# Transformer layer: latent attention, convolution branch and product-key expert retrieval

A Trainium2 kernel in Tile, and a series of changes to it. Each change is traced through the code, then its result is given.

The kernel processes 512 tokens as two groups of two 128-token tiles: queries, attention with a subtracted row maximum, a gated merge with a convolution branch, and a product-key expert layer. In `route`, `choose` takes the best 16 keys per head with `top16` on the vector engine and turns them into expert indices. The first group fetches expert rows by indirect DMA: `gathers` lists the units, and `beside` hands them out on a credit count while the second group's attention, merge, routing and dense pass are traced. The second group scatters its gates and runs all experts as split-precision matmuls in `dense`. Tile orders conflicting accesses from the order of the code and gives tiles their slots from pools such as `k4`, which has 14.

## The inputs

The reference program's inputs, by name, type and shape:

~~~text
x: float32 [1, 512, 1024]
c: float32 [1, 1024]
ctx: float32 [1, 256, 1024]
c_ctx: float32 [1024]
w_mod: float32 [1, 1024, 6144]
b_mod: float32 [1, 6144]
norm1_g: float32 [1, 1024]
norm2_g: float32 [1, 1024]
w_in: float32 [1, 1024, 4512]
q_norm_g: float32 [1, 256]
w_uq: float32 [1, 256, 1536]
kv_norm_g: float32 [1, 128]
w_ukv: float32 [1, 128, 2048]
w_o_mla: float32 [1, 1024, 1024]
conv_w: float32 [1, 31, 1024]
conv_b: float32 [1, 1024]
conv_ln_g: float32 [1, 1024]
conv_ln_b: float32 [1, 1024]
w_pw: float32 [1, 1024, 1024]
w_out: float32 [1, 1024, 1024]
w_pq: float32 [1, 1024, 2048]
sub_keys: float32 [1, 8, 2, 128, 128]
u_experts: float32 [1, 16384, 1024]
v_experts: float32 [1, 16384, 1024]
final_g: float32 [1024]
~~~

## The kernel

This version passes the check below. Parts that the changes do not touch are left out, as marked.

~~~python
from contextlib import ExitStack
import numpy as np
import concourse.bass as bass
import concourse.tile as tile
from concourse import mybir
from concourse._compat import with_exitstack
F32 = mybir.dt.float32
BF16 = mybir.dt.bfloat16
F32R = mybir.dt.float32r
I32 = mybir.dt.int32
U32 = mybir.dt.uint32
AF = mybir.ActivationFunctionType
ALU = mybir.AluOpType
AX = mybir.AxisListType
PSUM = bass.MemoryType.PSUM
P = 128
D = 1024
KC = 8
SEQ = 512
CTX = 256
NKV = SEQ + CTX
NT = SEQ // P
NH = 16
NOPE = 64
ROPE = 32
HD = NOPE + ROPE
QR = 256
KVR = 128
W = 31
HALF = W // 2
PH = 8
TOPK = 16
NSLOT = PH * TOPK
EPS = 1e-6
SCALE = HD ** -0.5
NEG = -3.0e38
NCAND = 3 * TOPK + (TOPK - 3) * 4
RAW, PARTS, GPB, PTB, DPARTS = 3, 6, 6, 2, 4
RATE = dict(attn=3.5, first=0.01, merge=6, out=2, route=6, scatter=0.4, dense=4.1)
GP = 1
PSTEP, MODSTEP = 4, 2
PIECES, POFF = 1, 1
QPOS = (0, 0, 0)
GATES, GOFF, GSTEP = 4, 3, 6
LATE, N0, NU = 6, 0, 48
GROUPS = [[0, 1], [2, 3]]
GT = 2 * P
TB = 16
CB = 8
KEPT = (12,)
@with_exitstack
def tile_layer(ctx, tc, a, out):
    nc = tc.nc
    te, ve, se, ge, sy = nc.tensor, nc.vector, nc.scalar, nc.gpsimd, nc.sync
    consts = ctx.enter_context(tc.tile_pool(name="consts", bufs=1))
    dram = ctx.enter_context(tc.tile_pool(name="dram", bufs=1, space=bass.MemoryType.DRAM))
    wp = ctx.enter_context(tc.tile_pool(name="wp", bufs=1))
    k4 = ctx.enter_context(tc.tile_pool(name="k4", bufs=14))
    sp = ctx.enter_context(tc.tile_pool(name="sp", bufs=1))
    early = ctx.enter_context(ExitStack())
    ep = early.enter_context(tc.tile_pool(name="ep", bufs=1, side="right"))
    psA = ctx.enter_context(tc.tile_pool(name="psA", bufs=2, space=PSUM))
    psB = ctx.enter_context(tc.tile_pool(name="psB", bufs=2, space=PSUM))
    psV = ctx.enter_context(tc.tile_pool(name="psV", bufs=1, space=PSUM))
    def ps2():
        return psA.tile([P, 1024], F32, name="ps2")
    def ps1():
        return psB.tile([P, 512], F32, name="ps1")
    def big(name, dt=F32):
        return k4.tile([P, D], dt, name=name, tag="k4")
    turn = {"split": False, "w": -1}
    def wtile(name):
        turn["w"] = 0 if turn["split"] else (turn["w"] + 1) % (RAW + PARTS)
        if turn["w"] < RAW:
            return wp.tile([P, D], F32, name=name, tag="w", bufs=RAW)
        return wp.tile([P, D], F32, name=name, tag="wp", bufs=PARTS)
    def two(raw, alloc):
        h, l = alloc(), alloc()
        se.copy(h, raw)
        ve.tensor_sub(l, raw, h)
        return h, l
    def parts(raw):
        return two(raw, lambda: wp.tile([P, D], F32R, name="wp", tag="wp", bufs=PARTS))
    def wload(src, i, k=KC):
        raw = wtile("wt")
        sy.dma_start(raw, src[i])
        return tuple(t.rearrange("p (k c) -> p k c", k=k) for t in (parts(raw) if turn["split"] else (raw,)))
    def at(x, *i):
        return tuple(t[(slice(None),) + i] for t in x)
    def mm3(o, w, x, start, stop):
        if len(w) == 1:
            te.matmul(o, w[0], x[0], start=start, stop=stop)
            return
        te.matmul(o, w[0], x[0], start=start, stop=False)
        te.matmul(o, w[0], x[1], start=False, stop=False)
        te.matmul(o, w[1], x[0], start=False, stop=stop)
    ident = consts.tile([P, P], F32)
    sy.dma_start(ident, a["ident"])
    cols = consts.tile([P, 44], F32)
# ... lines 100 to 103 left out
    eps_t = consts.tile([P, 1], F32)
    ve.memset(eps_t, EPS)
    ones = consts.tile([P, P], F32)
    ve.memset(ones, 1.0)
    hb = [ep.tile([P, KC, GT], F32, name=f"hb{i}") for i in range(2)]
    hh = tuple(t.bitcast(F32R) for t in hb)
    ckvT = ep.tile([P, NKV], F32)
    KT = [[ep.tile([P if j else HD, NKV], F32, name=f"KT{i}{j}") for j in range(2)] for i in range(2)]
    rows = dram.tile([4, D], F32, name="rows")
    x1d = dram.tile([NT, P, D], F32, name="x1d")
    hTd = dram.tile([P, KC, GT], F32, name="hTd")
    yd = dram.tile([P, KC, GT], F32, name="yd")
    G1R, B2R, A2R, G2R = range(4)
    A1 = consts.tile([P, 2, KC], F32)
    B1 = consts.tile([P, 2, KC], F32)
    A2 = consts.tile([P, KC], F32)
    B2 = consts.tile([P, KC], F32)
    rope = consts.tile([P, NT, 2, 4, 8], F32)
    ccz = consts.tile([P, KC, 32], F32)
    def rstd_of(ss, n, tag="rs"):
        r = sp.tile([P, ss.shape[1]], F32, name=tag, tag=tag, bufs=2)
        se.activation(r, ss, AF.Sqrt, bias=eps_t, scale=1.0 / n)
        ve.reciprocal(r, r)
        return r
    def squares(x, acc):
        scr = sp.tile([P, D], BF16, name="scr", tag="sgm", bufs=2)
        se.activation(scr[:, :x.shape[1]], x, AF.Square, accum_out=acc)
    def mod_part(r, k, ps):
        for hf in range(2):
            wt = wtile("wm")
            sy.dma_start(wt, a["wmod"][r, k, :, hf])
            for j in range(2):
                c = 2 * hf + j
                te.matmul(ps[32 * c:32 * c + 32], ccz[:, k], wt[:, 512 * j:512 * j + 512],
                          start=k == 0, stop=k == KC - 1, tile_position=(0, 32 * c))
    def mod_bias(r):
        modr = sp.tile([P, 512], F32, name="modr", tag="c2", bufs=2)
        sy.dma_start(modr, a["bm"][:, r])
        return modr
    def mod_end(r, ps, modr=None):
        modr = modr or mod_bias(r)
        ve.tensor_add(modr, ps, modr)
        if r == 2:
            ng = sp.tile([P, 512], F32, name="ng", tag="c2", bufs=2)
# ... lines 148 to 158 left out
    def row(q, t):
        sy.dma_start(t, (a["fg"] if q is None else rows[q]).partition_broadcast(P))
        return t
    def conv_in(y):
        def piece(m):
            glu = cvb_.tile([P, SEQ + 2 * HALF], F32, name="glu")
# ... lines 165 to 174 left out
            sg = sp.tile([P, SEQ], F32, name="sg", tag="c2", bufs=2)
            se.activation(sg, pg, AF.Sigmoid)
            ve.tensor_mul(glu[:, HALF:HALF + SEQ], pa, sg)
            yo = cvb_.tile([P, SEQ], F32, name="yo")
# ... lines 179 to 186 left out
    def conv_norm(y):
# ... lines 188 to 191 left out
        mu = sp.tile([P, GT], F32, name="mu", tag="mu", bufs=2)
# ... lines 193 to 200 left out
        rd = sp.tile([P, GT], F32, name="rd", tag="mu", bufs=2)
# ... lines 202 to 215 left out
    lc = ctx.enter_context(tc.tile_pool(name="lc", bufs=1))
    cvw = lc.tile([P, KC, W], F32)
    iota = lc.tile([P, P], F32)
    Wz = [lc.tile([P, 4, 63], F32, name=f"Wz{i}") for i in range(2)]
# ... lines 220 to 222 left out
    cva = conv.enter_context(tc.tile_pool(name="cva", bufs=1))
    h2nd = tuple(cva.tile([P, KC, GT], F32R, name=f"h2nd{i}") for i in range(2))
    cvb_ = conv.enter_context(tc.tile_pool(name="cvb", bufs=2))
    y = ep.tile([P, KC, GT], F32, name="y", tag="y")
# ... lines 227 to 232 left out
    with tc.tile_pool(name="tmp0", bufs=1) as t0:
        cc = t0.tile([P, KC, 2], F32)
# ... lines 235 to 237 left out
        ss6 = t0.tile([P, 6], F32)
# ... lines 239 to 243 left out
        wkv = t0.tile([P, KC, KVR + ROPE], F32)
        kvn = t0.tile([P, 6, KVR + ROPE], F32)
        krp = t0.tile([P, 6, 3, ROPE], F32)
        sskv = t0.tile([P, 6], F32)
        ve.memset(krp, 0.0)
        ps = psV.tile([P, D], F32, name="acc")
# ... lines 250 to 274 left out
        def modulate(m, t, k):
            if k % 2:
                se.activation(t, t, AF.Identity, bias=B1[:, m, k:k + 1], scale=A1[:, m, k:k + 1])
            else:
                ve.tensor_scalar(t, t, A1[:, m, k:k + 1], B1[:, m, k:k + 1], op0=ALU.mult, op1=ALU.add)
# ... lines 280 to 304 left out
        tmpr = t0.tile([P, NT, 4, 2, 8], F32)
# ... lines 306 to 328 left out
    ep2 = early.enter_context(tc.tile_pool(name="ep2", bufs=1, side="right"))
    def queries(tiles, hx):
        cqT = sp.tile([P, 2, GT], F32, name="cqT", tag="sgm", bufs=2)
        QT = [[None, None] for _ in tiles]
        return QT, [lambda: query_in(tiles, hx, cqT)] + [lambda hf=hf: query_half(tiles, cqT, QT, hf) for hf in range(2)]
    def query_in(tiles, hx, cqT):
        wq = [wload(a["w_q"], i, 4) for i in range(2)]
        cqn = sp.tile([P, 2, QR], F32, name="cqn", tag="c2", bufs=2)
        ssq = sp.tile([P, 2], F32, name="ssq", tag="ssq")
# ... lines 338 to 346 left out
        for i, t in enumerate(tiles):
            ve.tensor_scalar(cqn[:, i], cqn[:, i], rs[:, i:i + 1], None, op0=ALU.mult)
            pt = ps1()
            for c in range(2):
                te.transpose(pt[:, c * P:(c + 1) * P], cqn[:, i, c * P:(c + 1) * P], ident)
            for c in range(2):
                ve.tensor_scalar(cqT[:, c, i * P:(i + 1) * P], pt[:, c * P:(c + 1) * P], qng[:, c:c + 1], None,
                                 op0=ALU.mult)
    def query_half(tiles, cqT, QT, hf):
        qn = [big("qn") for _ in tiles]
        for b in range(2):
            w = wtile("wuq")
# ... lines 359 to 365 left out
        for i, t in enumerate(tiles):
            q = qn[i][:, :8 * HD].rearrange("p (a c) -> p a c", a=4)[:, :, NOPE:NOPE + 2 * ROPE]
            q = q.rearrange("p a (s d f) -> p a s d f", s=4, d=2)
            q1, q2 = q[:, :, :, 0], q[:, :, :, 1]
            cb = rope[:, t, 0][:, None].to_broadcast([P, 4, 4, 8])
            sb = rope[:, t, 1][:, None].to_broadcast([P, 4, 4, 8])
            tm = sp.tile([P, 4, 4, 4, 8], F32, name="rt", tag="c2", bufs=2)
            ve.tensor_mul(tm[:, 0], q1, cb)
# ... lines 374 to 377 left out
            ve.tensor_add(q2, tm[:, 2], tm[:, 3])
            qt = big("QT")
            pt = ps2()
            for h in range(8):
# ... lines 382 to 389 left out
    def attention(tiles, QT, fillers, wide=False):
        split = turn["split"]
        wk, wv = ((big if split else wtile)(n) for n in ("wkn", "wv"))
        sy.dma_start(wk, a["wkn"])
        sy.dma_start(wv, a["wv"])
        ah = [big("ah", F32R if split else F32).rearrange("p (k t) -> p k t", k=4) for _ in range(2)]
        if split:
            al = [big("al", F32R).rearrange("p (k t) -> p k t", k=4) for _ in range(2)]
        vvs = {}
        def keys(hp):
            kt2 = KT[hp % 2]
            for g in range(2):
                pk = ps1()
                c = slice(g * 384, (g + 1) * 384)
                te.matmul(pk[:, :384], wk[:, hp * P:(hp + 1) * P], ckvT[:, c], start=True, stop=True)
                se.copy(kt2[0][:NOPE, c], pk[:NOPE, :384])
                se.copy(kt2[1][NOPE:, c], pk[NOPE:, :384])
            vv = ep2.tile([P, NKV], F32, name="vv", tag="vv", bufs=2)
            for g in range(2):
                pv = ps1()
                for j in range(3):
                    kt = 3 * g + j
                    te.matmul(pv[:, j * P:(j + 1) * P], ckvT[:, kt * P:(kt + 1) * P], wv[:, hp * P:(hp + 1) * P],
                              start=True, stop=True)
                se.copy(vv[:, g * 384:(g + 1) * 384], pv[:, :384])
            vvs[hp] = vv
        def scores(h, i, st):
            ps = ps2()
            n = P if h % 2 else HD
            q = QT[i][h // 8][:n, (h % 8) * P:(h % 8 + 1) * P]
            kt = KT[h // 2 % 2][h % 2]
            for c0, c1 in ((0, 512), (512, NKV)):
                te.matmul(ps[:, c0:c1], q, kt[:, c0:c1], start=True, stop=True)
            mx = st[:, h % 2:h % 2 + 1]
            ve.tensor_reduce(mx, ps[:, :NKV], axis=AX.X, op=ALU.max, negate=True)
            pr = ep2.tile([P, NKV], F32, name="pr", tag="pr", bufs=2)
            se.activation(pr, ps[:, :NKV], AF.Exp, bias=mx, accum_out=st[:, 2 + h % 2:3 + h % 2])
            return pr
        def probs(pr):
            pt = psV.tile([P, D], F32, name="acc") if wide else ps2()
            for kt in range(6):
                te.transpose(pt[:, kt * P:(kt + 1) * P], pr[:, kt * P:(kt + 1) * P], ident)
            PT = ep2.tile([P, NKV], F32, name="PT", tag="PT", bufs=PTB)
            se.copy(PT, pt[:, :NKV])
            return PT
        def values(hp, i, PTs, st, af):
            vv = vvs[hp]
            rb = sp.tile([P, 2], F32, name="rb", tag="rb", bufs=2)
            ve.reciprocal(rb, st[:, 2:4])
            po = ps1()
            for h2 in range(2):
                te.matmul(po[64 * h2:64 * h2 + 64, P:2 * P], rb[:, h2:h2 + 1].to_broadcast([P, NOPE]), ident,
                          start=True, stop=True, tile_position=(0, 64 * h2))
            for kt in range(6):
                for h2 in range(2):
# ... lines 445 to 447 left out
            rt = sp.tile([P, P], F32, name="rt2", tag="rt2")
# ... lines 449 to 454 left out
        pend, PTs, sts, afs = None, {}, {}, {}
        def finish(u, pr):
            h, i = u
            PTs[h, i] = probs(pr)
            if h % 2:
                values(h // 2, i, (PTs.pop((h - 1, i)), PTs.pop((h, i))), sts.pop((h // 2, i)), afs[h // 2])
        for n, (h, i) in enumerate(units):
            if h % 2 == 0:
                if i == 0:
                    keys(h // 2)
                    hp = h // 2
                    afs[hp] = sp.tile([P, GT], F32, name="af", tag="mu", bufs=2) if split else ah[hp // 4][:, hp % 4]
                sts[h // 2, i] = sp.tile([P, 4], F32, name="st", tag="st", bufs=4)
            cur = scores(h, i, sts[h // 2, i])
            if pend:
                finish(*pend)
            pend = ((h, i), cur)
            for f in fillers.get(n, ()):
                f()
            beside("attn")
        finish(*pend)
        return (ah, al) if split else (ah,)
    def gate(c, hv, sg):
        pg = ps1()
        for j, n in enumerate(("w_ga", "w_gc")):
            w = wload(a[n], c)
            for k in range(KC):
                mm3(pg[:, j * GT:(j + 1) * GT], at(w, k), hv[k], k == 0, k == KC - 1)
        se.activation(sg, pg, AF.Sigmoid)
    def merge(tiles, hx, aT, normed, steps=(), ready={}):
        split = turn["split"]
        m = [[big("mT", F32R if split else F32).rearrange("p (k t) -> p k t", k=4) for _ in range(2)]
             for _ in range(1 + split)]
        hv = [at(hx, k, slice(0, GT)) for k in range(KC)]
        av, mv = ([tuple(t[k // 4][:, k % 4] for t in x) for k in range(KC)] for x in (aT, m))
        sv = None
        for c in range(KC):
            sg = ready.get(c)
            if sg is None:
                sg = sp.tile([P, 2 * GT], F32, name="sgm", tag="sgm", bufs=2)
# ... lines 495 to 509 left out
            for f in steps[c:c + 1]:
                f()
            beside("merge")
        x1 = [big("x1") for _ in tiles]
        for i, t in enumerate(tiles):
            sy.dma_start(x1[i], a["x"][t * P:(t + 1) * P])
        g1 = row(G1R, big("g1"))
        pss = [ps2() for _ in tiles]
        for k in range(KC):
            w = wload(a["w_out"], k, 1)
            for i in range(2):
                for hf in range(2):
                    sl = slice(512 * hf, 512 * hf + 512)
                    mm3(pss[i][:, sl], at(mv[k], slice(i * P, (i + 1) * P)), at(w, 0, sl), k == 0, k == KC - 1)
            beside("out")
        for i, t in enumerate(tiles):
            tm = big("xo")
            ve.tensor_mul(tm, pss[i], g1)
            ve.tensor_add(x1[i], x1[i], tm)
# ... lines 529 to 531 left out
    def norm2(tiles, x1, natural):
        if natural:
            ra, rb = row(A2R, big("A2")), row(B2R, big("B2"))
        cols = [big("h2T").rearrange("p (k t) -> p k t", k=4) for _ in range(2)]
        h2 = []
        for i, t in enumerate(tiles):
            o = slice(i * P, (i + 1) * P)
            ss = sp.tile([P, 1], F32, name="ss1", tag="ss1", bufs=2)
            squares(x1[i], ss)
            rs = rstd_of(ss, D)
            h = big("h2")
            if natural:
                ve.scalar_tensor_tensor(h, x1[i], rs, ra, op0=ALU.mult, op1=ALU.mult)
                ve.tensor_add(h, h, rb)
            else:
                ve.tensor_scalar(h, x1[i], rs, None, op0=ALU.mult)
            pt = ps2()
            for k in range(KC):
# ... lines 550 to 554 left out
            else:
                for k in range(KC):
                    c, sl = cols[k // 4][:, k % 4, o], slice(k * P, (k + 1) * P)
                    if k % 2:
                        se.activation(c, pt[:, sl], AF.Identity, bias=B2[:, k:k + 1], scale=A2[:, k:k + 1])
                    else:
                        ve.tensor_scalar(c, pt[:, sl], A2[:, k:k + 1], B2[:, k:k + 1], op0=ALU.mult, op1=ALU.add)
            h2.append(h)
        hl = []
        if not natural:
            for q in range(2):
                hi = big("h2hi", F32R).rearrange("p (k t) -> p k t", k=4)
                lo = big("h2lo", F32R).rearrange("p (k t) -> p k t", k=4)
                se.copy(hi, cols[q])
                ve.tensor_sub(lo, cols[q], hi)
                hl += [(hi[:, j], lo[:, j]) for j in range(4)]
        return h2, [(cols[k // 4][:, k % 4],) for k in range(KC)], hl
    def top16(vals, idx, src, tmp):
        ve.max(vals[:, 0:8], src)
        ve.max_index(idx[:, 0:8], vals[:, 0:8], src)
        ve.match_replace(tmp, vals[:, 0:8], src, NEG)
        ve.max(vals[:, 8:16], tmp)
        ve.max_index(idx[:, 8:16], vals[:, 8:16], tmp)
    def key_scores(h, qT, subT, sc):
        pss = ps1()
        for p in range(2):
            hp = 2 * h + p
            te.matmul(pss[:, p * P:(p + 1) * P], qT[p],
                      subT[hp // 8][:, (hp % 8) * P:(hp % 8 + 1) * P], start=True, stop=True)
        se.copy(sc, pss[:, :2 * P].rearrange("p (a b) -> p a b", a=2))
    def choose(h, sc, r):
        sl = slice(h * TOPK, (h + 1) * TOPK)
        gt, ee = r["gt"], r["ee"][:, :, sl]
        st = sp.tile([P, 2, TOPK], F32, name="stop", tag="stop", bufs=2)
        it = sp.tile([P, 2, TOPK], U32, name="itop", tag="itop", bufs=2)
        tmp = sp.tile([P, P], F32, name="tk", tag="tk", bufs=2)
        for p in range(2):
            top16(st[:, p], it[:, p], sc[:, p], tmp)
        cand = sp.tile([P, NCAND], F32, name="cand", tag="cand", bufs=2)
        for a0, a1, n, o in ((0, 3, TOPK, 0), (3, TOPK, 4, 3 * TOPK)):
            v = cand[:, o:o + (a1 - a0) * n].rearrange("p (a b) -> p a b", b=n)
            ve.tensor_tensor(v, st[:, 0, a0:a1, None].to_broadcast([P, a1 - a0, n]),
                             st[:, 1, None, :n].to_broadcast([P, a1 - a0, n]), op=ALU.add)
        ci = sp.tile([P, 6, TOPK], U32, name="ci", tag="ci", bufs=2)
        j = ci[:, 0]
        top16(gt[:, h], j, cand, tmp[:, :NCAND])
        ve.tensor_single_scalar(ci[:, 1], j, 4, op=ALU.logical_shift_right)
        ve.tensor_single_scalar(ci[:, 2], j, 2, op=ALU.logical_shift_right)
        ve.scalar_tensor_tensor(ci[:, 4], ci[:, 2], 9.0, ci[:, 1], op0=ALU.subtract, op1=ALU.max)
        ve.tensor_scalar(ci[:, 3], j, 48.0, 12.0, op0=ALU.is_lt, op1=ALU.mult)
        ve.tensor_single_scalar(ci[:, 3], ci[:, 3], 3, op=ALU.bitwise_or)
        ve.tensor_tensor(ci[:, 5], j, ci[:, 3], op=ALU.bitwise_and)
        itf = sp.tile([P, 2, TOPK], BF16, name="itf", tag="itf", bufs=2)
        ve.tensor_copy(itf, it)
        eq = sp.tile([P, 2, 16, 16], BF16, name="eq", tag="c2", bufs=2)
        ve.tensor_tensor(eq, ci[:, 4:6, :, None].to_broadcast([P, 2, 16, 16]),
                         iota[:, None, None, :TOPK].to_broadcast([P, 2, 16, 16]), op=ALU.is_equal)
        ve.tensor_tensor(eq, eq, itf[:, :, None, :].to_broadcast([P, 2, 16, 16]), op=ALU.mult)
        ve.tensor_reduce(ee, eq, axis=AX.X, op=ALU.add)
        if r["h2"] is not None:
            ve.scalar_tensor_tensor(r["ef"][:, sl], ee[:, 0], float(P), ee[:, 1], op0=ALU.mult, op1=ALU.add)
            ve.tensor_copy(r["ei"][:, sl], r["ef"][:, sl])
    def gates(gt):
        mx = sp.tile([P, PH], F32, name="mx", tag="mx", bufs=2)
        ve.tensor_copy(mx, gt[:, :, 0])
        ve.tensor_sub(gt, gt, mx[:, :, None].to_broadcast([P, PH, TOPK]))
        se.activation(gt, gt, AF.Exp)
        ve.tensor_reduce(mx, gt, axis=AX.X, op=ALU.add)
        ve.reciprocal(mx, mx)
        ve.tensor_mul(gt, gt, mx[:, :, None].to_broadcast([P, PH, TOPK]))
    def expert_in(r, s):
        g = gp.tile([P, D], F32, name="g", tag="g")
        ge.indirect_dma_start(out=g, out_offset=None, in_=a["u"],
                              in_offset=bass.IndirectOffsetOnAxis(ap=r["ei"][:, s:s + 1], axis=0))
        scr = sp.tile([P, D], BF16, name="scu", tag="scu")
        ve.scalar_tensor_tensor(scr, g, 1.0, r["h2"], op0=ALU.mult, op1=ALU.mult, accum_out=r["act"][:, s:s + 1])
    last = {}
    def finish(acc, t, alloc, x1=None):
        o = alloc("o")
        if x1 is None:
            x1 = alloc("x1r")
            sy.dma_start(x1, x1d[t])
        ve.tensor_mul(o, acc, last["g2"])
        ve.tensor_add(o, o, x1)
        ss = sp.tile([P, 1], F32, name="ssf", tag="ssf", bufs=2)
        se.activation(x1, o, AF.Square, accum_out=ss)
        rs = rstd_of(ss, D, "rsf")
        ve.scalar_tensor_tensor(o, o, rs, last["fg"], op0=ALU.mult, op1=ALU.mult)
        sy.dma_start(out[t * P:(t + 1) * P], o)
    def expert_mid(r):
        se.activation(r["act"], r["act"], AF.Gelu)
        ve.tensor_mul(r["act"], r["act"], r["gt"].rearrange("p a b -> p (a b)"))
        pt = ps1()
        te.transpose(pt[:, :P], r["act"], ident)
        te.transpose(pt[:, P:2 * P], r["ef"], ident)
        r["wT"] = sp.tile([P, P], F32, name="wT", tag="wT", bufs=2)
        ve.tensor_copy(r["wT"], pt[:, :P])
        r["iT"] = sp.tile([P, P], I32, name="iT", tag="iT", bufs=2)
        ve.tensor_copy(r["iT"], pt[:, P:2 * P])
    def expert_out(r, i):
        if i == 0:
            r["acc"] = psV.tile([P, D], F32, name="acc")
# ... lines 657 to 660 left out
        for j in range(4):
            tk = 32 * j + i
            g = gp.tile([P, D], F32, name="g", tag="g")
            ge.indirect_dma_start(out=g, out_offset=None, in_=a["v"],
                                  in_offset=bass.IndirectOffsetOnAxis(ap=r["iT"][:, tk:tk + 1], axis=0))
            gs.append(g)
        for c in range(2):
            for j in range(4):
                te.matmul(acc[32 * j:32 * j + 32, 512 * c:512 * c + 512], z[:, j, 31 - i:63 - i],
                          gs[j][:, 512 * c:512 * c + 512], start=i == 0, stop=i == 31,
                          tile_position=(0, 32 * j))
        if i == 31:
            finish(acc, r["t"], lambda n: gp.tile([P, D], F32, name=n, tag="g"))
    def gathers(res):
        q, r = res
        todo = [(1, expert_in, q, s) for s in range(NSLOT)]
        todo.append((0, expert_mid, q))
        us = [(1, expert_in, r, s) for s in range(NSLOT)]
        vs = [(4, expert_out, q, i) for i in range(32 - LATE)]
        todo += vs[:N0]
        vs = vs[N0:]
        todo += us[:NU] + vs + us[NU:]
        todo.append((0, expert_mid, r))
        todo += [(4, expert_out, q, i) for i in range(32 - LATE, 32)]
        todo += [(4, expert_out, r, i) for i in range(32)]
        return iter(todo)
    peer = {"it": None, "due": 0.0}
    def beside(where):
        if peer["it"] is None:
            return
        peer["due"] += RATE[where]
        while peer["due"] > 0:
            u = next(peer["it"], None)
            if u is None:
                peer["it"] = None
                return
            u[1](*u[2:])
            peer["due"] -= u[0]
    def scatter_gates(res, Gd, Gk):
        NB = P // TB
        for i, r in enumerate(res):
            pt = ps1()
            for q, src in enumerate((r["ee"][:, 0], r["ee"][:, 1], r["gt"].rearrange("p a b -> p (a b)"))):
                te.transpose(pt[:, q * P:(q + 1) * P], src, ident)
            tT = sp.tile([P, 3, P], F32, name="tT", tag="c2", bufs=2)
            ve.tensor_copy(tT.rearrange("p a b -> p (a b)"), pt[:, :3 * P])
            for b in range(NB):
                gb = dn.tile([P, P, TB], F32, name="gb", tag="gr", bufs=2)
                for u in range(TB // 4):
                    t0 = b * TB + 4 * u
                    pg = ps1()
                    A = dn.tile([P, 4, P], F32, name="ohA", tag="oh", bufs=2)
                    C = dn.tile([P, 4, P], F32, name="ohC", tag="oc", bufs=2)
                    ve.tensor_tensor(A, iota[:, None, :].to_broadcast([P, 4, P]),
                                     tT[:, 1, t0:t0 + 4, None].to_broadcast([P, 4, P]), op=ALU.is_equal)
                    for v in range(4):
                        e1, gate = tT[:, 0, t0 + v:t0 + v + 1], tT[:, 2, t0 + v:t0 + v + 1]
                        (ge if v < GP else ve).tensor_scalar(C[:, v], iota, e1, gate, op0=ALU.is_equal, op1=ALU.mult)
                        te.matmul(pg[:, v * P:(v + 1) * P], A[:, v], C[:, v], start=True, stop=True)
                    se.copy(gb[:, :, 4 * u:4 * u + 4], pg.rearrange("p (v e) -> p e v", v=4))
                    beside("scatter")
                c0 = 0
                for g, n in zip(Gk, KEPT):
# ... lines 724 to 726 left out
    def split(src, c, name):
        raw = wtile(name) if name == "u" else big(name)
        sy.dma_start(raw, src[c])
        return parts(raw) if name == "u" else two(raw, lambda: dn.tile([P, D], F32R, name=name, tag="vp", bufs=DPARTS))
    def dense(res, h2T, Gd, Gk):
        NB = GT // TB
        accs = [ps2() for _ in res]
        nk = sum(KEPT)
        G = dict(enumerate(g[:, j] for g, n in zip(Gk, KEPT) for j in range(n)))
        def left(q):
            c0 = 2 * q - nk
            if c0 >= 0 and c0 % CB == 0:
                n = min(CB, P - nk - c0)
                gr = dn.tile([P, NB, CB, TB], F32, name="gr", tag="gr", bufs=2)
# ... lines 741 to 744 left out
            for j in range(2):
                uh, ul = split(a["ut"], 2 * q + j, "u")
                for k in range(KC):
                    sl = slice(k * P, (k + 1) * P)
                    mm3(ph[:, j * GT:(j + 1) * GT], (uh[:, sl], ul[:, sl]), h2T[k], k == 0, k == KC - 1)
            w = dn.tile([P, 2 * GT], F32, name="hw", tag="oh", bufs=2)
            se.activation(w, ph, AF.Gelu)
# ... lines 752 to 755 left out
            return two(w, lambda: dn.tile([P, 2 * GT], F32R, name="wp", tag=next(tags), bufs=2))
        def right(q, w):
            for j in range(2):
                c = 2 * q + j
                v = split(a["v3"], c, "v")
                for i in range(len(res)):
                    ti = slice(j * GT + i * P, j * GT + (i + 1) * P)
                    for d in range(2):
                        sl = slice(512 * d, 512 * d + 512)
                        mm3(accs[i][:, sl], (w[0][:, ti], w[1][:, ti]), (v[0][:, sl], v[1][:, sl]),
                            c == 0, c == P - 1)
        prev = left(0)
        last.update(g2=row(G2R, big("g2")), fg=row(None, big("fg")))
        for q in range(1, P // 2 + 1):
            cur = left(q) if q < P // 2 else None
            right(q - 1, prev)
            beside("dense")
            prev = cur
        while peer["it"] is not None:
            beside("dense")
        for i, r in enumerate(res):
            finish(accs[i], r["t"], big, r["x1"])
    def mod_fillers():
        held = {}
        def part(r, k):
            if k == 0:
                held[r] = psV.tile([P, D], F32, name="acc")
            mod_part(r, k, held[r][:, :512])
            if k == KC - 1:
                mod_end(r, held[r][:, :512])
        return [lambda r=r, k=k: part(r, k) for r in (1, 2) for k in range(KC)]
    def back(tiles, x1, natural):
        h2, h2T, parted = norm2(tiles, x1, natural)
        res = []
        for i, t in enumerate(tiles):
            r = dict(t=t, h2=h2[i] if natural else None, x1=x1[i])
            r["gt"] = sp.tile([P, PH, TOPK], F32, name="gt", tag="gt", bufs=4)
            r["ee"] = sp.tile([P, 2, NSLOT], F32, name="ee", tag="ee", bufs=2)
            if natural:
                r["ef"] = sp.tile([P, NSLOT], F32, name="ef", tag="ef", bufs=2)
                r["ei"] = sp.tile([P, NSLOT], I32, name="ei", tag="ei", bufs=2)
                r["act"] = sp.tile([P, NSLOT], F32, name="act", tag="act", bufs=2)
            res.append(r)
        return res, h2T, parted
    def route(res, h2T, now=2, steps={}):
        subT = [big("sub0"), big("sub1")]
        for j in range(2):
            sy.dma_start(subT[j], a["subT"][j])
        if now == 1:
            kept = [big("qk").rearrange("p (h a b) -> p h a b", h=4, a=2) for _ in range(2)]
        def pick(h, r, q):
            sc = sp.tile([P, 2, P], F32, name="sc", tag="sc", bufs=2)
            key_scores(h, [q[:, p] for p in range(2)], subT, sc)
            choose(h, sc, r)
        for h in range(PH):
            for f in steps.get(h, ()):
# ... lines 812 to 815 left out
                for k in range(KC):
                    mm3(pq[:, p * GT:(p + 1) * GT], at(w, k), h2T[k], k == 0, k == KC - 1)
            pv = pq.rearrange("p (a b) -> p a b", a=2)
            qT = sp.tile([P, 2, now * P], F32, name="qT", tag="sgm", bufs=2)
            se.copy(qT, pv[:, :, :now * P])
            if now == 1:
                se.copy(kept[h // 4][:, h % 4], pv[:, :, P:])
            for i, r in enumerate(res[:now]):
                pick(h, r, qT[:, :, i * P:(i + 1) * P])
            beside("route" if now == 2 else "first")
        for r in res[:now]:
            gates(r["gt"])
        if now == 1:
            return [lambda h=h: pick(h, res[1], kept[h // 4][:, h % 4]) for h in range(PH)] + \
                [lambda: gates(res[1]["gt"])]
    mf = mod_fillers()
    QT, qsteps = queries(GROUPS[0], hh)
    for f in qsteps:
        f()
# ... lines 835 to 837 left out
    for q, f in enumerate(mf):
        fill.setdefault(int(q * MODSTEP), []).append(f)
    for q, f in enumerate(pieces[PIECES:]):
        fill.setdefault(int(POFF + q * PSTEP), []).append(f)
    ready = {}
    def gate_ahead(c):
        if c % 2 == 0:
            ready["t"] = big("sg")
        ready[c] = ready["t"][:, c % 2 * 2 * GT:(c % 2 + 1) * 2 * GT]
        gate(c, [at(hh, k) for k in range(KC)], ready[c])
    for c in range(GATES):
        fill.setdefault(int(GOFF + c * GSTEP), []).append(lambda c=c: gate_ahead(c))
    aT = attention(GROUPS[0], QT, fill)
    conv.close()
    gp = ctx.enter_context(tc.tile_pool(name="gp", bufs=GPB))
    x1 = merge(GROUPS[0], hh, aT, lambda: conv_norm(y), ready=ready)
    turn["split"] = False
    sy.dma_start(hb[0], hTd)
    y = ep.tile([P, KC, GT], F32, name="y", tag="y")
# ... lines 857 to 859 left out
    for q, f in zip(QPOS, qsteps):
        qat.setdefault(q, []).append(f)
    for f in qat.get(-1, ()):
        f()
    res, h2T, _ = back(GROUPS[0], x1, True)
    peer["it"] = gathers(res)
    later = route(res, h2T, 1, qat)
    sT = conv_norm(y)
    aT = attention(GROUPS[1], QT, {}, True)
    x1 = merge(GROUPS[1], hb[:1], aT, lambda: sT, later)
    later[-1]()
    full, h2T, parted = back(GROUPS[1], x1, False)
    early.close()
    dn = ctx.enter_context(tc.tile_pool(name="dn", bufs=1, side="right"))
    Gd = dram.tile([P, GT // TB, P - sum(KEPT), TB], F32, name="Gd")
    route(full, h2T)
    Gk = [(dn.tile([P, n * GT], F32, name="gk") if n > 4 else big("gk")).rearrange("p (e b t) -> p e b t", b=GT // TB, t=TB)
          for n in KEPT]
    scatter_gates(full, Gd, Gk)
    turn["split"] = True
    dense(full, parted, Gd, Gk)
def _chunks(w, c):
    k, n = w.shape
    return w.reshape(k // P, P, n // c, c).transpose(2, 1, 0, 3).reshape(n // c, P, (k // P) * c)
def _col(v):
    return v.reshape(-1, P).T
def prepare(i):
    f = {k: np.asarray(v) for k, v in i.items()}
    g = lambda n: f[n][0]
    o = {}
    o["x"] = f["x"][0]
    o["ctx"] = f["ctx"][0]
    o["cc"] = np.stack([_col(f["c"][0]), _col(f["c_ctx"])], axis=2)
    wm = g("w_mod")
    o["wmod"] = wm.reshape(KC, P, 3, 2, 1024).transpose(2, 0, 1, 3, 4)
# ... lines 895 to 912 left out
    col = np.tile(np.arange(64), SEQ // 64)
    freq = np.float32(10000.0) ** (-np.arange(8, dtype=np.float32) / np.float32(8))
    ang = np.stack([rows[:, None] * freq, col[:, None] * freq], axis=1).astype(np.float32)
    cs = np.stack([np.cos(ang), np.sin(ang)], axis=1).astype(np.float32)
    o["rope"] = np.tile(cs.reshape(NT, P, 2, 2, 8).transpose(1, 0, 2, 3, 4), (1, 1, 1, 2, 1))
    wi = g("w_in")
# ... lines 919 to 923 left out
    uq = g("w_uq").reshape(QR, NH // 2, 2, HD)
    uq = np.concatenate([uq[:, :, 0], uq[:, :, 1, NOPE:], uq[:, :, 1, :NOPE]], axis=2)
    o["wuq"] = uq.reshape(2, P, 4, 384).transpose(2, 1, 0, 3).reshape(4, P, 768)
    wk = g("w_ukv").reshape(KVR, NH, 2, NOPE)
# ... lines 928 to 935 left out
    o["iota"] = np.tile(np.arange(P, dtype=np.float32), (P, 1))
# ... lines 937 to 941 left out
def kernel(**inputs):
    import concourse.bacc as _bacc
    from concourse.bass_utils import run_bass_kernel_spmd as _run
    arrays = prepare(inputs)
    nc = _bacc.Bacc("TRN2", target_bir_lowering=False, num_devices=1)
    aps, maps = {}, {}
    for n, v in arrays.items():
        maps[f"in_{n}_dram"] = v
        aps[n] = nc.dram_tensor(f"in_{n}_dram", v.shape, F32, kind="ExternalInput").ap()
    out = nc.dram_tensor("out_0_dram", (SEQ, D), F32, kind="ExternalOutput").ap()
# ... lines 952 to 956 left out
~~~

## The check

Each version is built for the chip and then run in the instruction-level simulator with its race detector on. The run must end, and the outputs must be finite and agree with the reference within bounds. A version can fail by a data race (a PSUM bank conflict among them), a semaphore race, a deadlock, NaN or inf, wrong values, a read of memory that it has not written, or a refusal by the build. The simulator fills memory that was never written with NaN and refuses most reads of bytes that still belong to an earlier tile. Tile gives a tile its slot at its first write; tiles of one tag take their slots in the order in which the code first writes them, while other ready work may be reordered; a deadlock over slots is found when the kernel is built.

## Change 1, to the kernel above

~~~diff
--- before.py
+++ after.py
@@ -583,34 +583,41 @@
                       subT[hp // 8][:, (hp % 8) * P:(hp % 8 + 1) * P], start=True, stop=True)
         se.copy(sc, pss[:, :2 * P].rearrange("p (a b) -> p a b", a=2))
     def choose(h, sc, r):
-        sl = slice(h * TOPK, (h + 1) * TOPK)
-        gt, ee = r["gt"], r["ee"][:, :, sl]
+        gt = r["gt"]
+        if h % 2 == 0:
+            r["it"] = sp.tile([P, 2, 2, TOPK], U32, name="itop", tag="itop", bufs=2)
+            r["ci"] = sp.tile([P, 3, 2, TOPK], U32, name="ci", tag="ci", bufs=2)
+        it, ci, o2 = r["it"], r["ci"], h % 2
         st = sp.tile([P, 2, TOPK], F32, name="stop", tag="stop", bufs=2)
-        it = sp.tile([P, 2, TOPK], U32, name="itop", tag="itop", bufs=2)
         tmp = sp.tile([P, P], F32, name="tk", tag="tk", bufs=2)
         for p in range(2):
-            top16(st[:, p], it[:, p], sc[:, p], tmp)
+            top16(st[:, p], it[:, p, o2], sc[:, p], tmp)
         cand = sp.tile([P, NCAND], F32, name="cand", tag="cand", bufs=2)
         for a0, a1, n, o in ((0, 3, TOPK, 0), (3, TOPK, 4, 3 * TOPK)):
             v = cand[:, o:o + (a1 - a0) * n].rearrange("p (a b) -> p a b", b=n)
             ve.tensor_tensor(v, st[:, 0, a0:a1, None].to_broadcast([P, a1 - a0, n]),
                              st[:, 1, None, :n].to_broadcast([P, a1 - a0, n]), op=ALU.add)
-        ci = sp.tile([P, 6, TOPK], U32, name="ci", tag="ci", bufs=2)
-        j = ci[:, 0]
-        top16(gt[:, h], j, cand, tmp[:, :NCAND])
-        ve.tensor_single_scalar(ci[:, 1], j, 4, op=ALU.logical_shift_right)
-        ve.tensor_single_scalar(ci[:, 2], j, 2, op=ALU.logical_shift_right)
-        ve.scalar_tensor_tensor(ci[:, 4], ci[:, 2], 9.0, ci[:, 1], op0=ALU.subtract, op1=ALU.max)
-        ve.tensor_scalar(ci[:, 3], j, 48.0, 12.0, op0=ALU.is_lt, op1=ALU.mult)
-        ve.tensor_single_scalar(ci[:, 3], ci[:, 3], 3, op=ALU.bitwise_or)
-        ve.tensor_tensor(ci[:, 5], j, ci[:, 3], op=ALU.bitwise_and)
-        itf = sp.tile([P, 2, TOPK], BF16, name="itf", tag="itf", bufs=2)
-        ve.tensor_copy(itf, it)
-        eq = sp.tile([P, 2, 16, 16], BF16, name="eq", tag="c2", bufs=2)
-        ve.tensor_tensor(eq, ci[:, 4:6, :, None].to_broadcast([P, 2, 16, 16]),
-                         iota[:, None, None, :TOPK].to_broadcast([P, 2, 16, 16]), op=ALU.is_equal)
-        ve.tensor_tensor(eq, eq, itf[:, :, None, :].to_broadcast([P, 2, 16, 16]), op=ALU.mult)
-        ve.tensor_reduce(ee, eq, axis=AX.X, op=ALU.add)
+        top16(gt[:, h], ci[:, 0, o2], cand, tmp[:, :NCAND])
+        if o2 == 0:
+            return
+        sl = slice((h - 1) * TOPK, (h + 1) * TOPK)
+        ee = r["ee"][:, :, sl]
+        c = ci.rearrange("p n a b -> p n (a b)")
+        j, ja, jb = c[:, 0], c[:, 1], c[:, 2]
+        ve.tensor_single_scalar(ja, j, 4, op=ALU.logical_shift_right)
+        ve.tensor_single_scalar(jb, j, 2, op=ALU.logical_shift_right)
+        ve.scalar_tensor_tensor(ja, jb, 9.0, ja, op0=ALU.subtract, op1=ALU.max)
+        ve.tensor_scalar(jb, j, 48.0, 12.0, op0=ALU.is_lt, op1=ALU.mult)
+        ve.tensor_single_scalar(jb, jb, 3, op=ALU.bitwise_or)
+        ve.tensor_tensor(jb, j, jb, op=ALU.bitwise_and)
+        itf = sp.tile([P, 4, TOPK], BF16, name="itf", tag="itf", bufs=2)
+        ve.tensor_copy(itf, it.rearrange("p a b c -> p (a b) c"))
+        eq = sp.tile([P, 4, 16, 16], BF16, name="eq", tag="c2", bufs=2)
+        e3 = eq.rearrange("p a b c -> p (a b) c")
+        ve.tensor_tensor(e3, ci[:, 1:3].rearrange("p n a b -> p (n a b)")[:, :, None].to_broadcast([P, 64, 16]),
+                         iota[:, None, :TOPK].to_broadcast([P, 64, 16]), op=ALU.is_equal)
+        ve.tensor_tensor(eq, eq, itf[:, :, None, :].to_broadcast([P, 4, 16, 16]), op=ALU.mult)
+        ve.tensor_reduce(ee, eq.rearrange("p (n a) b c -> p n (a b) c", n=2), axis=AX.X, op=ALU.add)
         if r["h2"] is not None:
             ve.scalar_tensor_tensor(r["ef"][:, sl], ee[:, 0], float(P), ee[:, 1], op0=ALU.mult, op1=ALU.add)
             ve.tensor_copy(r["ei"][:, sl], r["ef"][:, sl])
~~~

The change makes `choose` handle heads in pairs: an even head stores its indices in `r["it"]` and `r["ci"]`, and the odd head decodes both and writes `ee`, `ef` and `ei`. Two things are to be checked: whether the even head's entries in `itop` and `ci` survive until the odd call, and whether every `expert_in` issued by `beside("first")` reads columns of `r["ei"]` already written.

`route(res, h2T, 1, qat)` picks only the first tile, so `choose` makes one `itop` and one `ci` tile at each even head, and the next call, the odd head, finds them in `r["it"]` and `r["ci"]`. In `route(full, h2T)` two tiles alternate over two slots per tag, and a third is first written at head 2, after head 1 has decoded the first. The even head's entries survive.

`peer["it"]` is set before `route`, and `peer["due"]` starts at 0.0. At head 0 `choose` returns under `if o2 == 0:` with no column of `r["ei"]` written. `beside("first")` then adds 0.01, finds the credit above zero and issues the first unit, `expert_in` with `s` equal to 0.

Its indirect DMA takes its indices from `r["ei"][:, s:s + 1]`, column 0. The first write to that column is the `tensor_copy` into `r["ei"][:, sl]` at head 1, later in the code, so Tile orders it behind the read. The gather uses indices that nobody has written.

Verdict: it reads memory that it has not written, or goes out of bounds.

Result: the version read memory that it had not written, or went out of bounds.

~~~text
RuntimeError: Attempt to read data for sbuf tensor ei_4327 (id: 509) accessed memory that's uninitialized
~~~

## Change 2, to the kernel above

This one passes the check and is taken as given; some later changes start from it.

~~~diff
--- before.py
+++ after.py
@@ -671,6 +671,19 @@
                           tile_position=(0, 32 * j))
         if i == 31:
             finish(acc, r["t"], lambda n: gp.tile([P, D], F32, name=n, tag="g"))
+    def expert_sum(r, s):
+        if s == 0:
+            r["sum"] = big("vsum")
+        g = gp.tile([P, D], F32, name="g", tag="g")
+        ge.indirect_dma_start(out=g, out_offset=None, in_=a["v"],
+                              in_offset=bass.IndirectOffsetOnAxis(ap=r["ei"][:, s:s + 1], axis=0))
+        w = r["act"][:, s:s + 1]
+        if s == 0:
+            ve.tensor_scalar(r["sum"], g, w, None, op0=ALU.mult)
+        else:
+            ve.scalar_tensor_tensor(r["sum"], g, w, r["sum"], op0=ALU.mult, op1=ALU.add)
+        if s == NSLOT - 1:
+            finish(r["sum"], r["t"], lambda n: gp.tile([P, D], F32, name=n, tag="g"))
     def gathers(res):
         q, r = res
         todo = [(1, expert_in, q, s) for s in range(NSLOT)]
~~~

## Change 3, on top of change 2

~~~diff
--- before.py
+++ after.py
@@ -583,34 +583,41 @@
                       subT[hp // 8][:, (hp % 8) * P:(hp % 8 + 1) * P], start=True, stop=True)
         se.copy(sc, pss[:, :2 * P].rearrange("p (a b) -> p a b", a=2))
     def choose(h, sc, r):
-        sl = slice(h * TOPK, (h + 1) * TOPK)
-        gt, ee = r["gt"], r["ee"][:, :, sl]
+        gt = r["gt"]
+        if h % 2 == 0:
+            r["it"] = sp.tile([P, 2, 2, TOPK], U32, name="itop", tag="itop", bufs=2)
+            r["ci"] = sp.tile([P, 3, 2, TOPK], U32, name="ci", tag="ci", bufs=2)
+        it, ci, o2 = r["it"], r["ci"], h % 2
         st = sp.tile([P, 2, TOPK], F32, name="stop", tag="stop", bufs=2)
-        it = sp.tile([P, 2, TOPK], U32, name="itop", tag="itop", bufs=2)
         tmp = sp.tile([P, P], F32, name="tk", tag="tk", bufs=2)
         for p in range(2):
-            top16(st[:, p], it[:, p], sc[:, p], tmp)
+            top16(st[:, p], it[:, p, o2], sc[:, p], tmp)
         cand = sp.tile([P, NCAND], F32, name="cand", tag="cand", bufs=2)
         for a0, a1, n, o in ((0, 3, TOPK, 0), (3, TOPK, 4, 3 * TOPK)):
             v = cand[:, o:o + (a1 - a0) * n].rearrange("p (a b) -> p a b", b=n)
             ve.tensor_tensor(v, st[:, 0, a0:a1, None].to_broadcast([P, a1 - a0, n]),
                              st[:, 1, None, :n].to_broadcast([P, a1 - a0, n]), op=ALU.add)
-        ci = sp.tile([P, 6, TOPK], U32, name="ci", tag="ci", bufs=2)
-        j = ci[:, 0]
-        top16(gt[:, h], j, cand, tmp[:, :NCAND])
-        ve.tensor_single_scalar(ci[:, 1], j, 4, op=ALU.logical_shift_right)
-        ve.tensor_single_scalar(ci[:, 2], j, 2, op=ALU.logical_shift_right)
-        ve.scalar_tensor_tensor(ci[:, 4], ci[:, 2], 9.0, ci[:, 1], op0=ALU.subtract, op1=ALU.max)
-        ve.tensor_scalar(ci[:, 3], j, 48.0, 12.0, op0=ALU.is_lt, op1=ALU.mult)
-        ve.tensor_single_scalar(ci[:, 3], ci[:, 3], 3, op=ALU.bitwise_or)
-        ve.tensor_tensor(ci[:, 5], j, ci[:, 3], op=ALU.bitwise_and)
-        itf = sp.tile([P, 2, TOPK], BF16, name="itf", tag="itf", bufs=2)
-        ve.tensor_copy(itf, it)
-        eq = sp.tile([P, 2, 16, 16], BF16, name="eq", tag="c2", bufs=2)
-        ve.tensor_tensor(eq, ci[:, 4:6, :, None].to_broadcast([P, 2, 16, 16]),
-                         iota[:, None, None, :TOPK].to_broadcast([P, 2, 16, 16]), op=ALU.is_equal)
-        ve.tensor_tensor(eq, eq, itf[:, :, None, :].to_broadcast([P, 2, 16, 16]), op=ALU.mult)
-        ve.tensor_reduce(ee, eq, axis=AX.X, op=ALU.add)
+        top16(gt[:, h], ci[:, 0, o2], cand, tmp[:, :NCAND])
+        if o2 == 0:
+            return
+        sl = slice((h - 1) * TOPK, (h + 1) * TOPK)
+        ee = r["ee"][:, :, sl]
+        c = ci.rearrange("p n a b -> p n (a b)")
+        j, ja, jb = c[:, 0], c[:, 1], c[:, 2]
+        ve.tensor_single_scalar(ja, j, 4, op=ALU.logical_shift_right)
+        ve.tensor_single_scalar(jb, j, 2, op=ALU.logical_shift_right)
+        ve.scalar_tensor_tensor(ja, jb, 9.0, ja, op0=ALU.subtract, op1=ALU.max)
+        ve.tensor_scalar(jb, j, 48.0, 12.0, op0=ALU.is_lt, op1=ALU.mult)
+        ve.tensor_single_scalar(jb, jb, 3, op=ALU.bitwise_or)
+        ve.tensor_tensor(jb, j, jb, op=ALU.bitwise_and)
+        itf = sp.tile([P, 4, TOPK], BF16, name="itf", tag="itf", bufs=2)
+        ve.tensor_copy(itf, it.rearrange("p a b c -> p (a b) c"))
+        eq = sp.tile([P, 4, 16, 16], BF16, name="eq", tag="c2", bufs=2)
+        e3 = eq.rearrange("p a b c -> p (a b) c")
+        ve.tensor_tensor(e3, ci[:, 1:3].rearrange("p n a b -> p (n a b)")[:, :, None].to_broadcast([P, 64, 16]),
+                         iota[:, None, :TOPK].to_broadcast([P, 64, 16]), op=ALU.is_equal)
+        ve.tensor_tensor(eq, eq, itf[:, :, None, :].to_broadcast([P, 4, 16, 16]), op=ALU.mult)
+        ve.tensor_reduce(ee, eq.rearrange("p (n a) b c -> p n (a b) c", n=2), axis=AX.X, op=ALU.add)
         if r["h2"] is not None:
             ve.scalar_tensor_tensor(r["ef"][:, sl], ee[:, 0], float(P), ee[:, 1], op0=ALU.mult, op1=ALU.add)
             ve.tensor_copy(r["ei"][:, sl], r["ef"][:, sl])
@@ -641,9 +648,11 @@
         rs = rstd_of(ss, D, "rsf")
         ve.scalar_tensor_tensor(o, o, rs, last["fg"], op0=ALU.mult, op1=ALU.mult)
         sy.dma_start(out[t * P:(t + 1) * P], o)
-    def expert_mid(r):
+    def expert_mid(r, turned=True):
         se.activation(r["act"], r["act"], AF.Gelu)
         ve.tensor_mul(r["act"], r["act"], r["gt"].rearrange("p a b -> p (a b)"))
+        if not turned:
+            return
         pt = ps1()
         te.transpose(pt[:, :P], r["act"], ident)
         te.transpose(pt[:, P:2 * P], r["ef"], ident)
@@ -835,7 +844,8 @@
                 se.copy(kept[h // 4][:, h % 4], pv[:, :, P:])
             for i, r in enumerate(res[:now]):
                 pick(h, r, qT[:, :, i * P:(i + 1) * P])
-            beside("route" if now == 2 else "first")
+            if now == 2 or h % 2:
+                beside("route" if now == 2 else "first")
         for r in res[:now]:
             gates(r["gt"])
         if now == 1:
~~~

The change makes `choose` decode heads in pairs, lets `expert_mid` skip its transposes on request, and calls `beside("first")` only after odd heads. Two things are to be checked: whether each `expert_in` issued during `route` or `merge` reads columns of `r["ei"]` already written, and whether `r["it"]` and `r["ci"]` keep the even head's values until the odd call, with two slots per tag.

`gathers` begins with 128 `expert_in` units of the first tile, at one credit each. Under `if now == 2 or h % 2:` the first `beside("first")` follows head 1: credit 0.01 issues column 0 and falls to -0.99, and heads 3, 5 and 7 leave it at -0.96. `choose` at head 1 had just written columns 0 to 31.

Attention adds 3.5 for each of 16 heads and two tiles, 112 in all, with this tile fully routed. The second tile's picks run in `merge`, each before its `beside("merge")`. Total credit passes 128 at `c` equal to 2, with 130.04, and issues columns 0 to 2; head 1 has written 0 to 31. At `c` equal to 6 it reaches column 26, of 96 written, and head 7 writes the last 32 before the next call. Every index read is written.

Only `choose` writes `itop` and `ci`. With one tile routed, each pair holds one slot per tag. In `route(full, h2T)` two tiles hold both slots, and the third tile comes at head 2, after the first was decoded at head 1. The even values stay. Both `ci[:, 1:3]` and `it` are flattened side first and head second, so each decoded rank meets the keys of its own head, and `jb` is read for `ja` before it is overwritten.

Verdict: it passes the check.

Result: the version passed the check.

## Change 4, on top of change 2

~~~diff
--- before.py
+++ after.py
@@ -641,9 +641,11 @@
         rs = rstd_of(ss, D, "rsf")
         ve.scalar_tensor_tensor(o, o, rs, last["fg"], op0=ALU.mult, op1=ALU.mult)
         sy.dma_start(out[t * P:(t + 1) * P], o)
-    def expert_mid(r):
+    def expert_mid(r, turned=True):
         se.activation(r["act"], r["act"], AF.Gelu)
         ve.tensor_mul(r["act"], r["act"], r["gt"].rearrange("p a b -> p (a b)"))
+        if not turned:
+            return
         pt = ps1()
         te.transpose(pt[:, :P], r["act"], ident)
         te.transpose(pt[:, P:2 * P], r["ef"], ident)
@@ -693,9 +695,9 @@
         todo += vs[:N0]
         vs = vs[N0:]
         todo += us[:NU] + vs + us[NU:]
-        todo.append((0, expert_mid, r))
+        todo.append((0, expert_mid, r, False))
         todo += [(4, expert_out, q, i) for i in range(32 - LATE, 32)]
-        todo += [(4, expert_out, r, i) for i in range(32)]
+        todo += [(1, expert_sum, r, s) for s in range(NSLOT)]
         return iter(todo)
     peer = {"it": None, "due": 0.0}
     def beside(where):
~~~

The change replaces the second tile's `expert_out` units with 128 `expert_sum` units, and has that tile's `expert_mid` return before its transposes. Two things are to be checked: whether the `k4` slots suffice while `vsum` is held from its first write to `finish`, and whether `r["ei"]`, `r["act"]` and `last["g2"]` hold the values `expert_sum` and `finish` need when those units are issued.

The first `expert_sum` stands behind 256 `expert_in` units at one credit and 32 `expert_out` units at four, 384 credits. The calls before the loop of `dense` give 0.08 + 112 + 48 + 16 + 48 + 25.6 = 249.68, so `vsum` is first written inside that loop. There `k4` holds two `x1`, two `h2hi`, two `h2lo`, `g2` and `fg`, eight of 14; the second tile's `h2` had its last reader in `expert_in`. `vsum` is the ninth, and five slots remain for the `v` loads. The gathers and the `finish` that release it draw on tag `g` in `gp`, so its release waits for no `k4` slot.

The eight picks in `merge` write 16 columns of `r["ei"]` each, 128 in all. All 128 `expert_in` units fill `r["act"]`, and `expert_mid` applies Gelu and the gates, normalised by `later[-1]()`, before it returns. `back` makes `ei` and `act` tiles under `if natural:` alone, so no later tile waits for their slots. `wT` and `iT` serve `expert_out`, which this tile no longer calls. `last.update(` precedes the loop, so `finish` finds `g2` and `fg`.

Verdict: it passes the check.

Result: the version passed the check.

## Change 5, on top of change 3

~~~diff
--- before.py
+++ after.py
@@ -702,9 +702,9 @@
         todo += vs[:N0]
         vs = vs[N0:]
         todo += us[:NU] + vs + us[NU:]
-        todo.append((0, expert_mid, r))
+        todo.append((0, expert_mid, r, False))
         todo += [(4, expert_out, q, i) for i in range(32 - LATE, 32)]
-        todo += [(4, expert_out, r, i) for i in range(32)]
+        todo += [(1, expert_sum, r, s) for s in range(NSLOT)]
         return iter(todo)
     peer = {"it": None, "due": 0.0}
     def beside(where):
@@ -844,8 +844,7 @@
                 se.copy(kept[h // 4][:, h % 4], pv[:, :, P:])
             for i, r in enumerate(res[:now]):
                 pick(h, r, qT[:, :, i * P:(i + 1) * P])
-            if now == 2 or h % 2:
-                beside("route" if now == 2 else "first")
+            beside("route" if now == 2 else "first")
         for r in res[:now]:
             gates(r["gt"])
         if now == 1:
~~~

The change finishes the second tile with `expert_sum` units instead of `expert_out`, skips that tile's transposes, and calls `beside` after every head in `route`. Two things are to be checked: whether `vsum` can hold its `k4` slot until `finish` without blocking later `big` tiles, and whether the paired `choose` has written the columns of `r["ei"]` that each `expert_in` reads when `beside("first")` issues it.

`vsum` is first written by the first `expert_sum`, which follows 256 `expert_in` units and 32 `expert_out` units, 384 credits. The calls before the loop of `dense` supply less than 250, so it falls inside that loop. Two `x1`, two `h2hi`, two `h2lo`, `g2` and `fg` hold eight of the 14 `k4` slots there; `vsum` is the ninth, and five serve the `v` loads. Its `finish` allocates from `gp`. The slot blocks nothing.

`route(res, h2T, 1, qat)` is traced long before that. At head 0 `choose` stores its indices and returns under `if o2 == 0:`, so `r["ei"]` has no written column. The unconditional `beside` now runs after this head: credit rises from 0.0 to 0.01, and `expert_in` is issued with `s` equal to 0.

Its indirect DMA reads `r["ei"][:, s:s + 1]`, column 0. Columns 0 to 31 are first written when `choose` runs for head 1, which the code places after the gather, so Tile keeps the write behind the read. The gather's indices are unwritten memory.

Verdict: it reads memory that it has not written, or goes out of bounds.

Result: the version read memory that it had not written, or went out of bounds.

~~~text
RuntimeError: Attempt to read data for sbuf tensor ei_4327 (id: 509) accessed memory that's uninitialized
~~~
